# A change to a kernel

A Trainium2 kernel in raw Bass. Each change is traced through the code before it is run; then its result is given, and at the end why.

## The inputs

From the reference program:

~~~python
D_MODEL = 1024
BATCH = 1
SEQ = 256
DEPTH = 1
PLE_DIM = 256
D_POOL = 512
POOL_WINDOWS = (2, 4, 8, 16)
N_POOL_GROUPS = len(POOL_WINDOWS)
POOL_GROUP = D_POOL // N_POOL_GROUPS
D_ATTN = D_MODEL - D_POOL
N_HEADS = 8
HEAD_DIM = D_ATTN // N_HEADS
MOBA_BLOCK = 256
MOBA_TOPK = 3
Q_CHUNK = 32
NUM_BUCKETS = 32
MAX_DISTANCE = 128
D_FF = 2816
CONV_WIDTH = 3
EPS = 1e-6
D_IN = D_POOL + 3 * D_ATTN
DEPTH_2 = 2
N_MEM = 256
N_MIXERS = 3
HEAD_DIM_2 = 64
MIX_HEADS = 12
MIX_WIDTH = MIX_HEADS * HEAD_DIM_2
XA_HEADS = 4
XA_WIDTH = XA_HEADS * HEAD_DIM_2
OUT_IN = MIX_WIDTH + XA_WIDTH
ROPE_THETA = 500000.0
ROT_DIM = HEAD_DIM_2 // 4
LN_EPS = 1e-5
RMS_EPS = 1e-6
DEEPNORM_ALPHA = (2.0 * DEPTH_2) ** 0.25
DEEPNORM_BETA = (8.0 * DEPTH_2) ** -0.25
NSA_KV_HEADS = 4
NSA_GROUP = MIX_HEADS // NSA_KV_HEADS
NSA_KV_WIDTH = NSA_KV_HEADS * HEAD_DIM_2
CMP_LEN = 32
CMP_STRIDE = 16
CMP_HIDDEN = 128
SEL_BLOCK = 64
SEL_TOPK = 16
WINDOW = 512
NSA_QBLOCK = 32
MLA_Q_RANK = 256
def setup_inputs(seed=0):
    out = dict(first_inputs(seed))
    for name, value in second_inputs(seed + 1).items():
        if name != "x":
            out[name + "_2"] = value
    return out
def setup_inputs(seed=0):
    import zlib
    import numpy as np
    out = dict(_drawn_inputs(seed))
    spreads = {}
    factors = {'conv_b': 3.584,
     'nsa_cmp_pe_2': 6.227,
     'mla_q_norm_2': 8.0,
     'mla_kv_norm_2': 8.0,
     'moe_b_grp_2': 6.314,
     'moe_b_exp_2': 8.0}
    for name, (base, spread) in spreads.items():
        noise = np.random.default_rng([zlib.crc32(name.encode()), seed]).standard_normal(out[name].shape)
        drawn = base * np.exp(spread * noise) if base else spread * noise
        out[name] = __import__('jax').numpy.asarray(drawn.astype(out[name].dtype))
    for name, factor in factors.items():
        out[name] = (out[name] * factor).astype(out[name].dtype)
    return out
~~~

## The kernel

This version passes the check below. Parts that the changes do not touch are left out, as marked.

~~~python
from contextlib import ExitStack
import numpy as np
import concourse.bass as bass
from concourse import mybir
F32 = mybir.dt.float32
F32R = mybir.dt.float32r
I32 = mybir.dt.int32
ALU = mybir.AluOpType
ACT = mybir.ActivationFunctionType
AX = mybir.AxisListType
T, D = 256, 1024
KC = 8
# ... lines 13 to 28 left out
def constants():
    ident = np.eye(128, dtype=np.float32)
# ... lines 31 to 54 left out
    row = np.concatenate([inv, cnt.reshape(-1), rank])
    row = np.broadcast_to(row, (128, row.size))
# ... lines 57 to 61 left out
C_ID, C_MASK, C_COK, C_INV, C_CNT, C_RANK, C_UP, C_ONE, C_IOTA = 0, 128, 384, 414, 438, 502, 506, 634, 762
C_TWO = C_IOTA + CAP
C_ALL = C_TWO + CAP
BLOCKS = [("g", 0), ("u", 0)]
# ... lines 66 to 68 left out
NHALF = 15
class Banks:
    def __init__(self, psum, full, evac):
        self.psum, self.full_sem, self.evac_sem = psum, full, evac
        self.fills, self.drains, self.at, self.turn, self.size = [0] * 8, [0] * 8, {}, 0, {}
        self.turn_side = 0
    def plan(self, stage, n, banks, own=True):
        self.size[stage] = n
        for i in range(n):
            b = banks[i % len(banks)]
            self.at[stage, i] = (b, self.fills[b], self.drains[b])
            self.fills[b] += own
            self.drains[b] += 1
    def work(self, stage, n, own=True):
        self.plan(stage, n, [(self.turn + i) % 4 for i in range(4)], own)
        self.turn = (self.turn + n) % 4
    def side(self, stage, n):
        self.plan(stage, n, [4 + (self.turn_side + i) % 4 for i in range(4)])
        self.turn_side = (self.turn_side + n) % 4
    def ap(self, stage, i):
        return self.psum[self.at[stage, i][0]]
# ... lines 90 to 92 left out
    def full(self, stage, i):
        b, f, _ = self.at[stage, i]
        return self.full_sem[b], f + 1
    def sem_full(self, stage, i):
        return self.full_sem[self.at[stage, i][0]]
    def sem_empty(self, stage, i):
        return self.evac_sem[self.at[stage, i][0]]
    def empty(self, stage, i):
        b, _, d = self.at[stage, i]
        return self.evac_sem[b], d + 1
    def all_empty(self, stage):
        last = {}
        for i in range(self.size[stage]):
            last[self.at[stage, i][0]] = self.empty(stage, i)
        return list(last.values())
# ... lines 108 to 119 left out
def build(nc, ins, out, const, onehot, scratch):
    ctx = ExitStack()
    with ctx:
        def sb(name, shape, dt=F32):
            return ctx.enter_context(nc.sbuf_tensor(name, shape, dt))
        def sem(name):
            return ctx.enter_context(nc.semaphore(name))
# ... lines 127 to 146 left out
        s_s, s_mx, s_ex, s_nm, s_pv = (sem(f"s_{n}") for n in ("s", "mx", "ex", "nm", "pv"))
# ... lines 148 to 152 left out
        s_msq, s_mnorm, s_mrope, s_qr, s_kp = (sem(f"s_{n}") for n in ("msq", "mnorm", "mrope", "qr", "kp"))
# ... lines 154 to 158 left out
        psum = [ctx.enter_context(nc.psum_tensor(f"ps{i}", [128, 512], F32)) for i in range(8)]
        B = Banks(psum, [sem(f"s_full{i}") for i in range(8)], [sem(f"s_evac{i}") for i in range(8)])
# ... lines 161 to 174 left out
        colv = sb("colv", [128, 112])
# ... lines 176 to 188 left out
        ident = cst[:, C_ID:C_ID + 128]
# ... lines 190 to 202 left out
        PSC, QN, KN, CW, CB, NROWS = 16, 20, 22, 23, 89, 111
# ... lines 204 to 247 left out
        pm = ar(2 * 672).rearrange("p (t n) -> p t n", t=2)
        cqT = ar(2 * T).rearrange("p (c t) -> p c t", c=2)
        ckT = ar(T).rearrange("p (c t) -> p c t", c=1)
        xqT2 = ar(2 * T).rearrange("p (c t) -> p c t", c=2)
        hf_ = hT[:, :, :].rearrange("p c t -> p (c t)")
        qks = [[a.rearrange("p (t h d) -> p t h d", t=2, h=4) for a in (ar(768), hf_[:, k * 768:k * 768 + 768])]
               for k in range(2)]
        trq = [ar(64).rearrange("p (h d) -> p h d", h=4) for _ in range(4)]
        vm = ar(2 * 768).rearrange("p (t h d) -> p t h d", t=2, h=12)
        qT3 = ar(12 * T).rearrange("p (h t) -> p h t", h=12)
        kT3 = ar(12 * T).rearrange("p (h t) -> p h t", h=12)
# ... lines 259 to 274 left out
        gmax, gs, m1, m2, rk = (sm(2) for _ in range(5))
# ... lines 276 to 350 left out
        def slot_of(name):
            return slots[name_of[name] % 3]
# ... lines 353 to 355 left out
        def first_piece(name):
            return units[name_of[name]]["pieces"][0]
        def used(p, c):
            return s_pc, 2 * p + 1 + c
# ... lines 360 to 376 left out
        for stage in ("rows", "rb", "pe"):
            B.side(stage, 1)
        for stage in ("q", "k", "v"):
# ... lines 380 to 391 left out
        for stage, n in (("mk1", 1), ("h2a", 2), ("mv1", 2), ("h2b", 2)):
# ... lines 393 to 401 left out
        for stage, n in (("kc", 6), ("ks", 3), ("ch0", 1), ("ch1", 1), ("qt", 3), ("cc0", 1), ("cc1", 1), ("kt", 1), ("cs", 2),
                         ("kw", 3), ("xq", 1), ("pt", 6)):
# ... lines 404 to 406 left out
        def moe_tiles(i):
            for t in range(2):
                B.work(f"xr{i}{t}", 2)
                B.work(f"lg{i}{t}", 1)
            B.work(f"lt{i}", 1)
            B.work(f"ct{i}", 1)
            settled[f"moe{i}"] = list(B.drains)
            B.plan(f"mo{i}", 4, [4, 5, 6, 7], own=False)
# ... lines 415 to 429 stand in the diff
            jobs = []
            for p in range(heads // 2):
                for t in range(2):
                    for half in range(2):
                        j = make(2 * p + half, t)
                        j.update(t=t, half=half, pair=p0 + p)
# ... lines 436 to 445 left out
        def nsa(h, t):
            mk, w = msk(t)
            r, c, kv = 64 * (h % 2), h // 2, h // 3
            q = qT2[r:r + 64, c, t * 128:t * 128 + 128]
            return dict(
                S=[(q, ksT[r:r + 64, kv + 1 - h % 2, 0:w], w, mk),
# ... lines 452 to 456 left out
        def mla(h, t):
            mk, w = msk(t)
# ... lines 459 to 469 left out
        for jobs in attn:
            for j in jobs:
                j.update(J=count, q0=tiles[-1], todo=[(q, s) for q, sp in enumerate(j["S"]) for s in range(sp[2] // 128)])
                tiles.append(tiles[-1] + len(j["S"]))
# ... lines 474 to 476 left out
        def prob(J):
            return units_p[J // 2 % 4][:, J % 2 * 512:J % 2 * 512 + 512]
        def unit_probs(u0, nq, w):
# ... lines 480 to 485 stand in the diff
            def consumed(name):
                if name in stage_of:
                    return B.full(*stage_of[name])
                return s_cut, units[name_of[name]]["pieces"][1]
            names = list(name_of)
            def load(name, wait=True):
# ... lines 492 to 494 left out
                for dst, src in units[u]["parts"]:
                    e.dma_start(dst(slots[u % 3]), src).then_inc(s_w[u % 3], 16)
            e.dma_start(x[:, 0, :], ins["x"][0, 0:128, :]).then_inc(s_xin[0], 16)
            e.dma_start(x[:, 1, :], ins["x"][0, 128:256, :]).then_inc(s_xin[1], 16)
            e.dma_start(ident, const[:, 0:128]).then_inc(s_id, 16)
# ... lines 500 to 546 left out
            def expert_half(i, n):
                src = half_source(i, n)
                c = src.shape[1]
                dst = halves[n % NHALF].rearrange("p (c n) -> p c n", c=c)
                e.dma_start(dst, src).then_inc(s_wh[n % NHALF], 16)
            def expert_loads(i, held, after):
# ... lines 553 to 577 left out
                with e.Else():
                    for n in range(NHALF, 96):
                        kind, p = BLOCKS[(n - NHALF) // 4]
# ... lines 581 to 597 left out
        def tensor_program(e):
            def claim(stage, i):
                sem_, n = B.free(stage, i)
                if n:
                    e.wait_ge(sem_, n)
                return B.ap(stage, i)
            def await_empty(*stages):
                for stage in stages:
                    for sem_, n in B.all_empty(stage):
                        e.wait_ge(sem_, n)
# ... lines 608 to 614 left out
            def turn_cols(stage, src, c0, chunks, step=128):
                for c in range(0, chunks, 2):
                    bk = claim(stage, c // 2)
                    m = min(2, chunks - c)
                    for q in range(2 * m):
                        cc = c0 + (c + q // 2) * step
                        ins_ = e.transpose(bk[:, q * 128:q * 128 + 128], src[:, q % 2, cc:cc + 128], ident)
                    ins_.then_inc(B.sem_full(stage, c // 2))
# ... lines 623 to 659 left out
            def cut(p):
                e.wait_ge(s_cut, p + 1)
                return [a[:, 0:piece[p][2]] for a in pieces[p % 4]]
# ... lines 663 to 689 left out
            def out_proj(stage, pair, p0):
                tok3(stage, 0, pair, 512, p0)
                bks = [claim(stage, 2 + t) for t in range(2)]
                for t in range(2):
                    for j in range(4):
                        pc = cut(p0 + 4 + j)
                        for q in range(2):
                            ins_ = three(bks[t][:, :], [a[:, 2 * j + q, t * 128:t * 128 + 128] for a in pair],
                                         [a[:, q * 512:q * 512 + 512] for a in pc], j == 0 and q == 0, j == 3 and q == 1)
                        if t == 0 and j == 3 or t == 1 and j == 0:
# ... lines 700 to 710 stand in the diff
                        if u >= 2:
                            old = jobs[2 * u - 3]
                            if old["S"][0][3] is None:
# ... lines 714 to 723 stand in the diff
                        for i in (2 * u - 6, 2 * u - 5):
                            j = jobs[i]
                            bk = claim(f"t{a}", i)
                            e.wait_ge(s_nm, j["J"] + 1)
                            for o, (q, s) in enumerate(j["todo"]):
# ... lines 729 to 734 stand in the diff
                        memory_beside(1, u - 5)
                    if u >= 4:
                        two = jobs[2 * u - 8:2 * u - 6]
                        t = two[0]["t"]
                        if t == 0:
                            claim(f"o{a}", two[0]["pair"])
                        if a == 1 and u == 4:
                            await_empty("pt")
                        ob = B.ap(f"o{a}", two[0]["pair"])
                        for i in (2 * u - 8, 2 * u - 7):
                            e.wait_ge(*B.empty(f"t{a}", i))
# ... lines 746 to 757 left out
            await_empty("h1")
# ... lines 759 to 841 left out
            for kv in range(2):
                for c in range(0, 5, 2):
# ... lines 844 to 846 left out
                    for q in range(2 * m):
                        c0 = 704 + kv * 256 + (c + q // 2) * 64
# ... lines 849 to 948 left out
            def few_tokens(i, s):
# ... lines 950 to 959 left out
                def project(kind, p, bank):
                    for ab in range(2):
                        e.wait_ge(s["xb" if ab else "xa"], p + 1)
                        for ee in range(2):
                            e.wait_ge(*half_loaded(i, half_number(kind, p, ee, ab)))
                        for c in range(4):
                            for ee in range(2):
                                k = 4 * ab + c
                                o = k * 128 + ee * 64
                                ins_ = e.matmul(bank[64 * ee:64 * ee + 64, :], xgs[p % 2][:, o:o + 64],
                                                half_view(kind, p, ee, ab)[:, c, :], start=(k == 0), stop=(k == 7))
                        ins_.then_inc(s["wf"])
# ... lines 972 to 1028 left out
            def many_tokens(i, s):
# ... lines 1030 to 1046 left out
                for ex in range(16):
                    p, ee = ex // 2, ex % 2
                    for kind in "gu":
                        for ab in range(2):
                            e.wait_ge(*half_loaded(i, half_number(kind, p, ee, ab)))
# ... lines 1052 to 1073 left out
            for t in range(2):
                e.wait_ge(s_x[t], 5)
                turn_row("x4", 2 * t, t, x)
# ... lines 1077 to 1084 stand in the diff
                ins_ = e.transpose(bk[:, q * 128:q * 128 + 128], pm[:, q % 2, (q // 2) * 128:(q // 2) * 128 + 128], ident)
            ins_.then_inc(B.sem_full("cq", 0))
            bk = claim("ck", 0)
# ... lines 1088 to 1130 stand in the diff
            experts(1)
        def vector_program(e):
            own, root, hi, job_tile = Own(s_dve), Tally(), Tally(), Tally()
            def settle():
                e.wait_ge(s_dve, own.n)
            def evac(stage, i, dst, src, scale=None, full=None):
                e.wait_ge(*(full or B.full(stage, i)))
                if scale is None:
                    e.tensor_copy(dst, src).then_inc(B.sem_empty(stage, i))
                else:
                    e.tensor_scalar(dst, src, scale, None, ALU.mult).then_inc(B.sem_empty(stage, i))
            def low(stage, i, dst, src, high, scale=None):
                e.wait_ge(s_hi, hi.next())
                if scale is None:
                    e.tensor_tensor(dst, src, high.bitcast(F32), ALU.subtract).then_inc(B.sem_empty(stage, i))
                else:
                    e.scalar_tensor_tensor(dst, src, scale, high.bitcast(F32), ALU.mult,
                                           ALU.subtract).then_inc(B.sem_empty(stage, i))
            def cut(p0, p1):
                for p in range(p0, p1):
                    u, j, m = piece[p]
                    phi, plo = pieces[p % 4]
                    e.wait_ge(s_cast, p + 1)
                    e.tensor_tensor(plo[:, 0:m], slots[u % 3][:, j * m:j * m + m], phi[:, 0:m].bitcast(F32),
                                    ALU.subtract).then_inc(s_cut)
# ... lines 1156 to 1178 left out
            def add_stats(stage, i, t, hf, full):
                half = slice(hf * 512, hf * 512 + 512)
# ... lines 1181 to 1200 left out
            def rope(x1, x2, k, lo, hi_, heads, tmp, p=128):
                n = hi_ - lo
                c, s = trig[0:p, 0, k, lo:hi_], trig[0:p, 1, k, lo:hi_]
                for _ in heads:
                    c, s = c.unsqueeze(1), s.unsqueeze(1)
                c, s = c.broadcast_to([p, *heads, n]), s.broadcast_to([p, *heads, n])
                settle()
                e.tensor_tensor(tmp[0], x1, c, ALU.mult)
                e.tensor_tensor(tmp[1], x2, s, ALU.mult)
                e.tensor_tensor(tmp[2], x1, s, ALU.mult)
                own.step(e.tensor_tensor(tmp[3], x2, c, ALU.mult))
# ... lines 1212 to 1217 stand in the diff
                for u in range(n + 5):
                    if u < n:
                        ms = unit_stats(jobs[2 * u]["J"] // 2)
                        for i in (2 * u, 2 * u + 1):
                            j = jobs[i]
                            J, nq = j["J"], len(j["S"])
# ... lines 1224 to 1230 stand in the diff
                                    e.tensor_tensor_reduce(L[:, c], b[:, c], mk, 1.0, 3.0e38, ALU.add, ALU.min,
                                                           ms[:, 0, m:m + 1]).then_inc(s_mx)
                                else:
                                    e.tensor_reduce(ms[:, 0, m:m + 1], b[:, c], AX.X, ALU.min).then_inc(s_mx)
                    if 1 <= u <= n:
                        two = jobs[2 * u - 2:2 * u]
                        nq = len(two[0]["S"])
                        ms = unit_stats(two[0]["J"] // 2)
                        e.wait_ge(s_ex, tiles[two[1]["J"] + 1])
                        gates = two[0].get("gates")
                        if gates is None:
                            e.reciprocal(ms[:, 2, 0:2 * nq], ms[:, 1, 0:2 * nq]).then_inc(s_rc)
                        else:
                            own.step(e.reciprocal(ms[:, 2, 0:2 * nq], ms[:, 1, 0:2 * nq]))
# ... lines 1245 to 1250 stand in the diff
                        e.wait_ge(*B.full(f"t{a}", i))
                        if J >= 4:
                            e.wait_ge(s_pv, J - 3)
                        e.tensor_copy(Tr[J % 4][:, 0:w], B.ap(f"t{a}", i)[:, 0:w]).then_inc(B.sem_empty(f"t{a}", i))
                    if a == 0 and 4 <= u <= 7:
                        cut(first_piece("out0") + u - 4, first_piece("out0") + u - 3)
# ... lines 1257 to 1373 left out
            def gated(t, hf):
                half = slice(hf * 512, hf * 512 + 512)
# ... lines 1376 to 1395 left out
            def rope_heads(t, b0, heads):
                hh = pj[:, t, b0:b0 + heads * 64].rearrange("p (h d) -> p h d", h=heads)
# ... lines 1398 to 1480 left out
            def mixed(stage, gain_loads, p0, ahead):
                cut(p0 + ahead, p0 + 8)
                for t in range(2):
                    add_stats(stage, t, t, 0, used(p0 + 3, t))
                for t in range(2):
                    add_stats(stage, 2 + t, t, 1, (s_pc, 2 * p0 + (16 if t else 9)))
                    layer_norm(t, gain_loads)
# ... lines 1488 to 1563 left out
            def few_tokens(i, s):
# ... lines 1565 to 1584 left out
                for p in range(8):
# ... lines 1586 to 1589 left out
                    e.tensor_tensor(Lb[p % 2][:, :], Lb[p % 2][:, :], psum[1][:, :], ALU.mult).then_inc(s["hm"])
                    if p == 0:
                        for b in (2, 3):
                            e.wait_ge(s["wb"], b + 1)
                            e.tensor_copy((Tb[1], Tb[2])[b - 2][:, :], psum[4 + b][:, :]).then_inc(s["bb"])
# ... lines 1595 to 1597 left out
            def many_tokens(i, s):
                e.wait_ge(s["gh"], 1)
                e.tensor_copy(gT[0:16, :], psum[0][0:16, 0:256]).then_inc(s["mo"])
                for n in range(64):
                    e.wait_ge(s["ua"], n + 1)
                    tm = tms[n % 3]
                    e.tensor_tensor(tm, tm, psum[1 + n % 3][:, 256:512], ALU.mult).then_inc(s["uv"])
            experts(0)
            p0 = first_piece("m0")
            cut(p0, p0 + 1)
# ... lines 1608 to 1617 stand in the diff
                root.next()
            e.wait_ge(s_rstd, root.n)
            for t in range(2):
                for n, (c0, w) in enumerate(((0, 256), (256, 128))):
                    e.tensor_scalar(pm[:, t, c0:c0 + w], pm[:, t, c0:c0 + w], rsm[:, n, t:t + 1], None,
                                    ALU.mult).then_inc(s_mnorm)
            tr = [a[:, 0:16] for a in tmp4]
# ... lines 1625 to 1662 stand in the diff
            def settle():
                e.wait_ge(s_act, own.n)
            def evac(stage, i, dst, src, scale=None, full=None):
                e.wait_ge(*(full or B.full(stage, i)))
                if scale is None:
                    e.copy(dst, src).then_inc(B.sem_empty(stage, i))
                else:
                    e.mul(dst, src, scale).then_inc(B.sem_empty(stage, i))
            def high(stage, i, dst, src, scale=None, full=None):
                e.wait_ge(*(full or B.full(stage, i)))
                if scale is None:
                    e.copy(dst, src).then_inc(s_hi)
                else:
                    e.mul(dst, src, scale).then_inc(s_hi)
# ... lines 1677 to 1680 left out
            def cast(p0, p1):
                for p in range(p0, p1):
                    u, j, m = piece[p]
                    if p == 0:
                        e.wait_ge(s_first, 16)
                    elif j == (0 if u else 2):
                        e.wait_ge(s_w[u % 3], 16 * units[u]["parts_so_far"])
                    if p >= 4:
                        e.wait_ge(s_pc, 2 * (p - 4) + 2)
                    e.copy(pieces[p % 4][0][:, 0:m], slots[u % 3][:, j * m:j * m + m]).then_inc(s_cast)
            def row_squares(t):
                e.activation(z[:, t, :], x[:, t, :], ACT.Square, accum_out=sq[:, t:t + 1]).then_inc(s_sq)
            def half_squares(stage, i, t, hf):
                n = squares.next()
                e.wait_ge(*B.empty(stage, i))
                if n > 1:
# ... lines 1697 to 1702 stand in the diff
                for u in range(n + 5):
                    if u < n:
                        ms = unit_stats(jobs[2 * u]["J"] // 2)
                        for i in (2 * u, 2 * u + 1):
                            j = jobs[i]
                            J, nq = j["J"], len(j["S"])
                            P = prob(J)
                            if u >= 4:
                                e.wait_ge(*B.full(f"t{a}", i - 8))
# ... lines 1712 to 1718 stand in the diff
                        cast(first_piece("out0") + u - 3, first_piece("out0") + u - 2)
# ... lines 1720 to 1725 stand in the diff
                        e.wait_ge(*B.full(f"t{a}", i))
                        if J >= 4:
                            e.wait_ge(s_pv, J - 3)
                        e.copy(Tr[J % 4][:, 0:w], B.ap(f"t{a}", i)[:, 0:w]).then_inc(B.sem_empty(f"t{a}", i))
# ... lines 1730 to 1892 left out
            def few_tokens(i, s):
# ... lines 1894 to 1904 left out
                for p in range(8):
# ... lines 1906 to 1911 left out
                    else:
                        for b in range(2):
                            e.wait_ge(s["wb"], b + 1)
                            e.copy((Pb[2], Tb[0])[b][:, :], psum[4 + b][:, :]).then_inc(s["ba"])
# ... lines 1916 to 1920 left out
                    e.copy(Pb[p % 2][:, :], psum[1][:, :]).then_inc(s["ht"])
                keep_down(7)
            def many_tokens(i, s):
                for ex in range(16):
# ... lines 1925 to 1927 left out
                    e.copy(gbcs[ex % 2], psum[0][:, 0:256]).then_inc(s["y0"])
                    for f in range(4):
# ... lines 1930 to 1933 left out
                        e.activation(tms[n % 3], psum[1 + n % 3][:, 0:256], ACT.Silu).then_inc(s["ua"])
            experts(0)
            p0 = first_piece("m0")
            cast(p0, p0 + 2)
# ... lines 1938 to 1982 stand in the diff
            def gain(i, row):
                e.dma_start(gains[i][:, :], row.partition_broadcast(128)).then_inc(s_g[i], 16)
            def inverse_root(dst):
# ... lines 1986 to 1994 stand in the diff
                    P = unit_probs(U, nq, w)
                    e.drain()
                    e.tensor_tensor(P, P, unit_stats(U)[:, 2, 0:2 * nq].unsqueeze(2).broadcast_to([128, 2 * nq, w]),
                                    ALU.mult).then_inc(s_nm, 2)
            e.drain()
# ... lines 2000 to 2003 left out
            e.drain()
            e.memset(relx[32:33, :], 1.0).then_inc(s_relx)
            for sem_, n in B.all_empty("u"):
                e.wait_ge(sem_, n)
            e.wait_ge(s_cst, 16)
            for g in range(4):
                src = uT[:, g, :]
                for k in range(g + 1):
                    sh = 1 << k
                    dst = (pA, pB)[k % 2]
                    e.drain()
                    e.tensor_copy(dst[:, 0:sh], src[:, 0:sh])
                    e.drain()
                    e.tensor_tensor(dst[:, sh:T], src[:, sh:T], src[:, 0:T - sh], ALU.add)
                    src = dst
                e.drain()
# ... lines 2020 to 2049 left out
            for hf in range(2):
                half = slice(hf * 512, hf * 512 + 512)
# ... lines 2052 to 2081 left out
            def experts(i):
# ... lines 2083 to 2085 left out
                with e.If(n <= CAP):
                    e.wait_ge(s["pl"], 2)
                    e.wait_ge(s_gate, i + 1)
                    for t in range(2):
                        e.drain()
# ... lines 2091 to 2093 left out
                    e.drain()
                    e.sem_inc(s_join, 1)
                with e.Else():
                    for n64 in range(64):
# ... lines 2098 to 2102 left out
                        e.drain()
                        e.tensor_tensor(yes[ex % 2][:, f * 256:f * 256 + 256], tms[n64 % 3], gbcs[ex % 2],
                                        ALU.mult).then_inc(s["pl"])
                    e.drain()
# ... lines 2107 to 2111 left out
                        add_shift(4 + 2 * i, 2 + 2 * i)
            experts(0)
# ... lines 2114 to 2126 stand in the diff
            for t in range(2):
                inverse_root(rstd[:, t:t + 1])
                if t == 0:
# ... lines 2130 to 2164 left out
        return nc.dram_tensor(name, a.shape, _mybir.dt.from_np(a.dtype), kind="ExternalInput").ap()
# ... lines 2166 to 2174 left out
~~~

## The check

Each version is built for the chip and then run in the instruction-level simulator with its race detector on. The run must end, and the outputs must be finite and agree with the reference within bounds. A version can fail by a data race, a semaphore race, a deadlock, NaN or inf, wrong values, a read of memory that it has not written, or a refusal by the build. The simulator fills memory that was never written with NaN and refuses most reads of bytes that still belong to an earlier tile. The race detector takes semaphore waits and drains, with what follows from them, as order. Queue order serves between TensorE's matmuls and transposes, except in the row-tile case below; on another engine it does not order a compute instruction's write after an earlier compute instruction's read, whatever the distance. It also counts as data races, when nothing orders them, two engines on one PSUM bank and 32-partition quadrant, reads included; two matmuls from different row tiles of one tiling mode into one bank and quadrant; and two Pool instructions in which different Q7 cores both read or both write the same 16 partitions, the cores being counted from each operand's start partition. A wait on an engine's compute instruction covers its earlier compute instructions. Most reads of SBUF or PSUM bytes last written under another tensor's name are refused, padding included.

## Change 1, to the kernel above

~~~diff
--- before.py
+++ after.py
@@ -415,15 +415,14 @@
         moe_tiles(0)
         B.work("x4", 4)
         B.work("m", 4, own=False)
-        for stage, n in (("xq2", 1), ("cq", 1), ("ck", 1)):
-            B.work(stage, n)
-        for n in range(6):
-            B.work(f"mp{n}", 2)
-            if n >= 2:
-                B.work(f"mt{n - 2}", 2)
-        for n in (4, 5):
-            B.work(f"mt{n}", 2)
+        for stage, n in (("cq", 1), ("ck", 1)):
+            B.side(stage, n)
+        for stage in ("mp0", "mp1", "mp2", "mp3", "mt0", "mt1"):
+            B.work(stage, 2)
         attention_tiles(2, 32, 8)
+        for stage in ("mt2", "mt3", "mp4", "mp5", "mt4", "mt5"):
+            B.plan(stage, 2, [2, 3])
+        B.plan("xq2", 1, [2])
         B.work("ob", 4, own=False)
         moe_tiles(1)
         def pair_jobs(heads, make, p0=0):
@@ -480,6 +479,10 @@
             return units_p[u0 % 4][:, :].rearrange("p (m s) -> p m s", m=2 * nq)[:, :, 0:w]
         def unit_stats(u0):
             return mrs[u0 % 4]
+        def scores(a, u, half):
+            if a == 2 and u < 12:
+                return psum[u % 2][:, half * 256:half * 256 + 256]
+            return psum[2 * ((u + (a == 2)) % 2) + half]
         def sync_program(e):
             stage_of = {"mk0": ("kv0", 0), "mv0": ("kv0", 1), "mk1": ("mk1", 0), "mv1": ("mv1", 1), "ple": ("ple", 3),
                         "cmp": ("ch1", 0), "uq": ("mp4", 1), "ukv": ("mp5", 1)}
@@ -700,11 +703,54 @@
                             ins_.then_inc(s_pc, 1)
                         elif t == 1:
                             ins_.then_inc(s_pc, 2)
+            wq_ = slot_of("uq")[:, 0:2304].rearrange("p (c n) -> p c n", c=2)
+            wk_ = slot_of("ukv")[:, 0:1536]
+            def project(n):
+                part, kind = n // 2, n % 2
+                for t in range(2):
+                    bk = claim(f"mp{n}", t)
+                    if kind == 0:
+                        for k in range(2):
+                            ins_ = e.matmul(bk[:, 0:384], cqT[:, k, t * 128:t * 128 + 128],
+                                            wq_[:, k, part * 384:part * 384 + 384], start=(k == 0), stop=(k == 1))
+                    else:
+                        ins_ = e.matmul(bk[:, :], ckT[:, 0, t * 128:t * 128 + 128], wk_[:, part * 512:part * 512 + 512],
+                                        start=True, stop=True)
+                    ins_.then_inc(B.sem_full(f"mp{n}", t))
+            def turn_heads(n):
+                part, kind = n // 2, n % 2
+                src = qks[kind][part % 2]
+                if kind == 0:
+                    e.wait_ge(s_qr, 2 * part + 2)
+                else:
+                    await_empty(f"mp{n}")
+                    e.wait_ge(s_kp, 2 * part + 2)
+                for hh in range(2):
+                    bk = claim(f"mt{n}", hh)
+                    for q in range(4):
+                        h, t = 2 * hh + q // 2, q % 2
+                        ins_ = e.transpose(bk[0:96, q * 128:q * 128 + 128], src[:, t, h, :], ident)
+                    ins_.then_inc(B.sem_full(f"mt{n}", hh))
             def attention(a):
                 jobs = attn[a]
                 n = len(jobs) // 2
                 for b in range(4):
                     e.wait_ge(B.evac_sem[b], settled[a][b])
+                def beside(u):
+                    if u == 1:
+                        turn_heads(2)
+                    elif u == 2:
+                        turn_heads(3)
+                    elif u == 3:
+                        project(4)
+                    elif u == 4:
+                        project(5)
+                    elif u == 5:
+                        turn_heads(4)
+                    elif u == 6:
+                        turn_heads(5)
+                    elif u == 7:
+                        turn_cols("xq2", pm, 416, 2)
                 for u in range(n + 4):
                     if u < n:
                         two = jobs[2 * u:2 * u + 2]
@@ -714,10 +760,16 @@
                                 e.wait_ge(s_ex, tiles[old["J"] + 1])
                             else:
                                 e.wait_ge(s_mx, tiles[old["J"] + 1])
+                        if a == 2 and u == 4:
+                            await_empty("mt2", "mt3")
+                        if a == 2 and u == 8:
+                            await_empty("mt4", "mt5")
+                        if a == 2 and u == 12:
+                            await_empty("xq2")
                         for q in range(len(two[0]["S"])):
                             for j in two:
                                 lq, kk, w, mk = j["S"][q]
-                                ins_ = e.matmul(psum[2 * (u % 2) + j["half"]][:, q * 256:q * 256 + w], lq, kk,
+                                ins_ = e.matmul(scores(a, u, j["half"])[:, q * 256:q * 256 + w], lq, kk,
                                                 start=True, stop=True)
                         ins_.then_inc(s_s, 2)
                     if 3 <= u <= n + 2:
@@ -729,6 +781,8 @@
                                 c = q * 256 + s * 128
                                 ins_ = e.transpose(bk[:, o * 128:o * 128 + 128], prob(j["J"])[:, c:c + 128], ident)
                             ins_.then_inc(B.sem_full(f"t{a}", i))
+                    if a == 2:
+                        beside(u)
                     if a == 0 and u < 4:
                         memory_beside(0, u)
                     if a == 0 and 5 <= u < 9:
@@ -1077,8 +1131,6 @@
             await_empty("x4")
             tok3("m", 0, h1, 512, first_piece("m0"))
             tok3("m", 2, h1, 160, first_piece("m1"))
-            await_empty("m")
-            turn_cols("xq2", pm, 416, 2)
             bk = claim("cq", 0)
             e.wait_ge(s_mnorm, 4)
             for q in range(4):
@@ -1088,43 +1140,15 @@
             for q in range(2):
                 ins_ = e.transpose(bk[:, q * 128:q * 128 + 128], pm[:, q, 256:384], ident)
             ins_.then_inc(B.sem_full("ck", 0))
-            wq_ = slot_of("uq")[:, 0:2304].rearrange("p (c n) -> p c n", c=2)
-            wk_ = slot_of("ukv")[:, 0:1536]
-            def project(n):
-                part, kind = n // 2, n % 2
-                for t in range(2):
-                    bk = claim(f"mp{n}", t)
-                    if kind == 0:
-                        for k in range(2):
-                            ins_ = e.matmul(bk[:, 0:384], cqT[:, k, t * 128:t * 128 + 128],
-                                            wq_[:, k, part * 384:part * 384 + 384], start=(k == 0), stop=(k == 1))
-                    else:
-                        ins_ = e.matmul(bk[:, :], ckT[:, 0, t * 128:t * 128 + 128], wk_[:, part * 512:part * 512 + 512],
-                                        start=True, stop=True)
-                    ins_.then_inc(B.sem_full(f"mp{n}", t))
-            def turn_heads(n):
-                part, kind = n // 2, n % 2
-                src = qks[kind][part % 2]
-                if kind == 0:
-                    e.wait_ge(s_qr, 2 * part + 2)
-                else:
-                    await_empty(f"mp{n}")
-                    e.wait_ge(s_kp, 2 * part + 2)
-                for hh in range(2):
-                    bk = claim(f"mt{n}", hh)
-                    for q in range(4):
-                        h, t = 2 * hh + q // 2, q % 2
-                        ins_ = e.transpose(bk[0:96, q * 128:q * 128 + 128], src[:, t, h, :], ident)
-                    ins_.then_inc(B.sem_full(f"mt{n}", hh))
             e.wait_ge(*loaded("uq"))
             e.wait_ge(*loaded("ukv"))
             await_empty("cq", "ck")
-            for n in range(6):
+            for n in range(4):
                 project(n)
-                if n >= 2:
-                    turn_heads(n - 2)
-            turn_heads(4)
-            turn_heads(5)
+            for n in range(2):
+                turn_heads(n)
+            for i in (2, 3):
+                e.wait_ge(*B.empty("m", i))
             attention(2)
             await_empty("o2")
             out_proj("ob", (yTr, hTr), first_piece("ob0"))
@@ -1212,6 +1236,37 @@
                 settle()
                 own.step(e.tensor_tensor(x1, tmp[0], tmp[1], ALU.subtract))
                 return e.tensor_tensor(x2, tmp[2], tmp[3], ALU.add)
+            def second_queries(part):
+                if part == 2:
+                    e.wait_ge(*B.full("mt0", 1))
+                n = 2 * part
+                evac(f"mp{n}", 1, qks[0][part % 2][:, 1, :, :],
+                     B.ap(f"mp{n}", 1)[:, 0:384].rearrange("p (h d) -> p h d", h=4))
+            def rope_queries(part):
+                qk = qks[0][part % 2]
+                for t in range(2):
+                    e.wait_ge(*B.empty(f"mp{2 * part}", t))
+                    rope(qk[:, t, :, 64:80], qk[:, t, :, 80:96], t, 8, 24, [4], trq).then_inc(s_qr)
+                    e.wait_ge(s_qr, 2 * part + t + 1)
+            def turned_heads(n):
+                part, kind = n // 2, n % 2
+                dst, h0 = (qT3, kT3)[kind], 4 * part + 2
+                evac(f"mt{n}", 1, dst[0:96, h0:h0 + 2, :], B.ap(f"mt{n}", 1)[0:96, :].rearrange("p (h t) -> p h t", h=2),
+                     None if kind else -float(96.0 ** -0.5))
+            def latent_beside(u):
+                if u == 0:
+                    rope_queries(1)
+                elif u == 1:
+                    turned_heads(2)
+                elif u == 2:
+                    turned_heads(3)
+                elif u == 3:
+                    second_queries(2)
+                    rope_queries(2)
+                elif u == 5:
+                    turned_heads(4)
+                elif u == 6:
+                    turned_heads(5)
             def attention(a, out_dst):
                 jobs = attn[a]
                 n = len(jobs) // 2
@@ -1224,7 +1279,7 @@
                             e.wait_ge(s_s, J + 1)
                             if u >= 4:
                                 e.wait_ge(*B.full(f"t{a}", i - 8))
-                            b, L = psum[2 * (u % 2) + j["half"]], prob(J)
+                            b, L = scores(a, u, j["half"]), prob(J)
                             for q, (lq, kk, w, mk) in enumerate(j["S"]):
                                 c, m = slice(q * 256, q * 256 + w), j["half"] * nq + q
                                 if mk is not None:
@@ -1245,6 +1300,8 @@
                             settle()
                             r4 = ms[:, 2, :].rearrange("p (h q) -> p h q", h=2)
                             e.tensor_tensor(r4, r4, gates, ALU.mult).then_inc(s_rc)
+                    if a == 2:
+                        latent_beside(u)
                     if 3 <= u <= n + 2:
                         i = 2 * u - 5
                         J, w = jobs[i]["J"], 128 * len(jobs[i]["todo"])
@@ -1608,10 +1665,9 @@
             for t in range(2):
                 turned_low("x4", 2 * t, t, (hTr, yTr))
             cut(p0 + 1, p0 + 4)
-            for n, (c0, w) in enumerate(((0, 512), (512, 160))):
-                p0 = first_piece(f"m{n}")
-                cut(p0 + 4, p0 + 8)
-                evac("m", 2 * n + 1, pm[:, 1, c0:c0 + w], B.ap("m", 2 * n + 1)[:, 0:w], None, used(p0 + 3, 1))
+            p0 = first_piece("m0")
+            cut(p0 + 4, p0 + 8)
+            evac("m", 1, pm[:, 1, 0:512], B.ap("m", 1)[:, 0:512], None, used(p0 + 3, 1))
             e.wait_ge(s_msq, 4)
             for n, w in enumerate((256, 128)):
                 e.tensor_scalar(rsm[:, n, :], sqm[:, n, :], 1.0 / w, 1e-6, ALU.mult, ALU.add).then_inc(s_var)
@@ -1625,38 +1681,21 @@
             for t in range(2):
                 rope(pm[:, t, 384:400], pm[:, t, 400:416], t, 8, 24, [], tr).then_inc(s_mrope)
                 e.wait_ge(s_mrope, t + 1)
+            p0 = first_piece("m1")
+            cut(p0 + 4, p0 + 6)
+            evac("m", 3, pm[:, 1, 512:672], B.ap("m", 3)[:, 0:160], None, used(p0 + 3, 1))
             e.wait_ge(*B.full("cq", 0))
             for c in range(2):
                 ins_ = e.tensor_scalar(cqT[:, c, :], B.ap("cq", 0)[:, c * 256:c * 256 + 256], colv[:, QN + c:QN + c + 1],
                                        None, ALU.mult)
             ins_.then_inc(B.sem_empty("cq", 0))
-            evac("ck", 0, ckT[:, 0, :], B.ap("ck", 0)[:, 0:256], colv[:, KN:KN + 1])
-            def project(n):
-                part, kind = n // 2, n % 2
-                if kind:
-                    return
-                qk = qks[0][part % 2]
-                if part == 2:
-                    e.wait_ge(*B.full("mt0", 1))
-                evac(f"mp{n}", 1, qk[:, 1, :, :], B.ap(f"mp{n}", 1)[:, 0:384].rearrange("p (h d) -> p h d", h=4))
-                for t in range(2):
-                    e.wait_ge(*B.empty(f"mp{n}", t))
-                    ins_ = rope(qk[:, t, :, 64:80], qk[:, t, :, 80:96], t, 8, 24, [4], trq)
-                    ins_.then_inc(s_qr)
-                    e.wait_ge(s_qr, 2 * part + t + 1)
-            def turned_heads(n):
-                part, kind = n // 2, n % 2
-                dst, h0 = (qT3, kT3)[kind], 4 * part + 2
-                evac(f"mt{n}", 1, dst[0:96, h0:h0 + 2, :], B.ap(f"mt{n}", 1)[0:96, :].rearrange("p (h t) -> p h t", h=2),
-                     None if kind else -float(96.0 ** -0.5))
-            for n in range(6):
-                project(n)
-                if n >= 2:
-                    turned_heads(n - 2)
-            turned_heads(4)
-            turned_heads(5)
+            second_queries(0)
+            rope_queries(0)
+            second_queries(1)
+            turned_heads(0)
+            turned_heads(1)
             attention(2, 0)
-            mixed("ob", 5, first_piece("ob0"), 4)
+            mixed("ob", 5, first_piece("ob0"), 2)
             experts(1)
         def scalar_program(e):
             own, squares = Own(s_act), Tally()
@@ -1697,6 +1736,41 @@
                     e.wait_ge(s_ssq, n - 1)
                 e.activation(Lb[0][:, :], z[:, t, hf * 512:hf * 512 + 512], ACT.Square,
                              accum_out=ss4[:, t, hf:hf + 1]).then_inc(s_ssq)
+            def first_queries(part):
+                if part == 2:
+                    e.wait_ge(*B.full("mt0", 1))
+                n = 2 * part
+                evac(f"mp{n}", 0, qks[0][part % 2][:, 0, :, :],
+                     B.ap(f"mp{n}", 0)[:, 0:384].rearrange("p (h d) -> p h d", h=4))
+            def keys_and_values(part):
+                if part == 2:
+                    e.wait_ge(*B.full("mt1", 1))
+                n = 2 * part + 1
+                for t in range(2):
+                    e.wait_ge(*B.full(f"mp{n}", t))
+                    b4 = B.ap(f"mp{n}", t)[:, :].rearrange("p (h d) -> p h d", h=4)
+                    e.copy(qks[1][part % 2][:, t, :, 0:64], b4[:, :, 0:64])
+                    e.copy(vm[:, t, 4 * part:4 * part + 4, :], b4[:, :, 64:128]).then_inc(B.sem_empty(f"mp{n}", t))
+            def turned_heads(n):
+                part, kind = n // 2, n % 2
+                dst, h0 = (qT3, kT3)[kind], 4 * part
+                evac(f"mt{n}", 0, dst[0:96, h0:h0 + 2, :], B.ap(f"mt{n}", 0)[0:96, :].rearrange("p (h t) -> p h t", h=2),
+                     None if kind else -float(96.0 ** -0.5))
+            def latent_beside(u):
+                if u == 1:
+                    turned_heads(2)
+                elif u == 2:
+                    turned_heads(3)
+                elif u == 3:
+                    first_queries(2)
+                elif u == 4:
+                    keys_and_values(2)
+                elif u == 5:
+                    turned_heads(4)
+                elif u == 6:
+                    turned_heads(5)
+                elif u == 7:
+                    evac("xq2", 0, xqT2, B.ap("xq2", 0)[:, :].rearrange("p (c t) -> p c t", c=2), -0.125)
             def attention(a, out_dst):
                 jobs = attn[a]
                 n = len(jobs) // 2
@@ -1712,7 +1786,7 @@
                             for q, (lq, kk, w, mk) in enumerate(j["S"]):
                                 c, m = slice(q * 256, q * 256 + w), j["half"] * nq + q
                                 e.wait_ge(s_mx, j["q0"] + q + 1)
-                                src = psum[2 * (u % 2) + j["half"]] if mk is None else P
+                                src = scores(a, u, j["half"]) if mk is None else P
                                 e.activation(P[:, c], src[:, c], ACT.Exp, bias=ms[:, 0, m:m + 1], scale=-1.0,
                                              accum_out=ms[:, 1, m:m + 1]).then_inc(s_ex)
                     if a == 0 and 3 <= u <= 6:
@@ -1720,6 +1794,8 @@
                     if a == 0 and u in (4, 9):
                         i = u // 9
                         evac("kv0", i, (mv if i else mkT)[:, 0, :, :], B.ap("kv0", i)[:, :].rearrange("p (c t) -> p c t", c=2))
+                    if a == 2:
+                        latent_beside(u)
                     if 3 <= u <= n + 2:
                         i = 2 * u - 6
                         J, w = jobs[i]["J"], 128 * len(jobs[i]["todo"])
@@ -1938,45 +2014,29 @@
             for t in range(2):
                 turned_high("x4", 2 * t, t, hTr)
             cast(p0 + 2, p0 + 4)
-            for n, (c0, w) in enumerate(((0, 512), (512, 160))):
-                p0 = first_piece(f"m{n}")
-                cast(p0 + 4, p0 + 8)
-                evac("m", 2 * n, pm[:, 0, c0:c0 + w], B.ap("m", 2 * n)[:, 0:w], None, used(p0 + 3, 0))
-            for sem_, n in B.all_empty("m"):
-                e.wait_ge(sem_, n)
+            p0 = first_piece("m0")
+            cast(p0 + 4, p0 + 8)
+            evac("m", 0, pm[:, 0, 0:512], B.ap("m", 0)[:, 0:512], None, used(p0 + 3, 0))
+            for i in range(2):
+                e.wait_ge(*B.empty("m", i))
             for t in range(2):
                 for n, (c0, w) in enumerate(((0, 256), (256, 128))):
                     if t or n:
                         e.wait_ge(s_msq, 2 * t + n)
                     e.activation(Lb[0][:, 0:w], pm[:, t, c0:c0 + w], ACT.Square, accum_out=sqm[:, n, t:t + 1]).then_inc(s_msq)
-            evac("xq2", 0, xqT2, B.ap("xq2", 0)[:, :].rearrange("p (c t) -> p c t", c=2), -0.125)
-            def project(n):
-                part, kind = n // 2, n % 2
-                qk = qks[kind][part % 2]
-                if part == 2:
-                    e.wait_ge(*B.full(f"mt{n - 4}", 1))
-                if kind == 0:
-                    evac(f"mp{n}", 0, qk[:, 0, :, :], B.ap(f"mp{n}", 0)[:, 0:384].rearrange("p (h d) -> p h d", h=4))
-                    return
-                for t in range(2):
-                    e.wait_ge(*B.full(f"mp{n}", t))
-                    b4 = B.ap(f"mp{n}", t)[:, :].rearrange("p (h d) -> p h d", h=4)
-                    e.copy(qk[:, t, :, 0:64], b4[:, :, 0:64])
-                    e.copy(vm[:, t, 4 * part:4 * part + 4, :], b4[:, :, 64:128]).then_inc(B.sem_empty(f"mp{n}", t))
-            def turned_heads(n):
-                part, kind = n // 2, n % 2
-                dst, h0 = (qT3, kT3)[kind], 4 * part
-                evac(f"mt{n}", 0, dst[0:96, h0:h0 + 2, :], B.ap(f"mt{n}", 0)[0:96, :].rearrange("p (h t) -> p h t", h=2),
-                     None if kind else -float(96.0 ** -0.5))
-            for n in range(6):
-                project(n)
-                if n >= 2:
-                    turned_heads(n - 2)
-            turned_heads(4)
-            turned_heads(5)
+            p0 = first_piece("m1")
+            cast(p0 + 4, p0 + 6)
+            evac("m", 2, pm[:, 0, 512:672], B.ap("m", 2)[:, 0:160], None, used(p0 + 3, 0))
+            evac("ck", 0, ckT[:, 0, :], B.ap("ck", 0)[:, 0:256], colv[:, KN:KN + 1])
+            first_queries(0)
+            keys_and_values(0)
+            first_queries(1)
+            keys_and_values(1)
+            turned_heads(0)
+            turned_heads(1)
             attention(2, 0)
             p0 = first_piece("ob0")
-            cast(p0 + 4, p0 + 8)
+            cast(p0 + 2, p0 + 8)
             experts(1)
         def pool_program(e):
             root = Tally()
@@ -1986,9 +2046,20 @@
                 e.wait_ge(s_var, root.next())
                 e.drain()
                 e.tensor_tensor(dst, dst, half_pow[:, 0:dst.shape[-1]], ALU.pow).then_inc(s_rstd)
+            def rope_keys(part):
+                if part == 1:
+                    e.wait_ge(*used(first_piece("m1") + 3, 1))
+                for t in range(2):
+                    if part == 2:
+                        e.wait_ge(*B.full("mt1", 1))
+                    e.drain()
+                    e.tensor_copy(qks[1][part % 2][:, t, :, 64:96],
+                                  pm[:, t, 384:416].unsqueeze(1).broadcast_to([128, 4, 32])).then_inc(s_kp)
             def attention(a):
                 jobs = attn[a]
                 for u in range(len(jobs) // 2):
+                    if a == 2 and u == 2:
+                        rope_keys(2)
                     j = jobs[2 * u]
                     U, nq, w = j["J"] // 2, len(j["S"]), j["S"][0][2]
                     e.wait_ge(s_rc, U + 1)
@@ -2114,13 +2185,8 @@
             for n in range(2):
                 inverse_root(rsm[:, n, :])
             e.wait_ge(s_mrope, 2)
-            for part in range(3):
-                for t in range(2):
-                    if part == 2:
-                        e.wait_ge(*B.full("mt1", 1))
-                    e.drain()
-                    e.tensor_copy(qks[1][part % 2][:, t, :, 64:96],
-                                  pm[:, t, 384:416].unsqueeze(1).broadcast_to([128, 4, 32])).then_inc(s_kp)
+            for part in range(2):
+                rope_keys(part)
             attention(2)
             e.wait_ge(s_pv, 80)
             norm_gains(1, 0)
~~~

### Trace

1. The hunks in diff order.
 - Bank plan: `cq`, `ck` move to side banks 4-7. `mp0..mp3`, `mt0`, `mt1` stay on banks 0-3. `mt2, mt3, mp4, mp5, mt4, mt5` go on `[2, 3]` after `attention_tiles(2, 32, 8)`, and `xq2` on `[2]`.
 - `scores(a, u, half)`: for a=2, u<12 both halves share bank `u % 2`; for u≥12 the bank pair is shifted.
 - Tensor: `project`/`turn_heads` move up, `beside(u)` and three `await_empty` are added, the tail is shortened, `await_empty("m")` goes.
 - Vector: `second_queries`, `rope_queries`, `turned_heads`, `latent_beside`; evacuation of `m` 3 later; cuts split 2 + 6.
 - Scalar: the matching half, with `ck` now evacuated here.
 - Pool: `rope_keys`, part 2 at u=2 of attention(2).

2. Plan order against issue order. On banks 2 and 3 the plan is mt2, mt3, mp4, mp5, mt4, mt5, then xq2 on bank 2. `beside` issues u=1 `turn_heads(2)`, 2 `turn_heads(3)`, 3 `project(4)`, 4 `project(5)`, 5 and 6 `turn_heads(4)`, `(5)`, 7 `turn_cols("xq2", ...)`. The two orders agree, so each `full` count names its own fill. Each `claim` waits for the previous drain of that bank. Evacuations of bank 3 are vector, vector, vector, scalar (mp5, t=1), vector, vector. Can two engines' increments of `evac_sem[3]` meet? Each follows a fill whose claim waited for the earlier increment, so they are ordered.

3. Score banks. 12 MLA heads give units 0..11 and 4 memory heads give 12..15, which fits the 32 in `attention_tiles(2, 32, 8)`. Unit 0 writes within bank 0's columns 0:256 and 256:512, unit 1 bank 1, unit 2 bank 0 again. Before unit 2, TensorE waits on `jobs[1]`, the second job of unit 0, through `s_mx` or `s_ex`. Unit 11 uses bank 1. Unit 12 has `2 * ((12 + 1) % 2)` = 2, so banks 2, 3, after `await_empty("xq2")` for bank 2 and `await_empty("mt4", "mt5")` at u=8 for bank 3. Unit 13 uses banks 0, 1 and waits on `jobs[23]`, in unit 11, whose count also covers unit 10. Units 14 and 15 wait on 12 and 13, which held the same pairs.

4. Do two halves in one bank break anything? Each matmul is `start=True, stop=True`, so nothing accumulates across. The PSUM page of the Trainium skill says `first_mm` clears bits, not data, so the second leaves columns 0:256 intact. Row tiles: MLA operands come from `qT3`/`kT3`, filled at `dst[0:96, ...]` for every head, so both halves share one row placement. Memory heads, which may alternate 64-row halves, start at unit 12 with a bank per half. `s_s` rises by 2 only after both matmuls, so VectorE does not read half 0 during half 1. A ScalarE read of the same bank would need `mk is None`; `mla` takes `mk, w = msk(t)`, whose body is left out, but the same `msk` feeds the masked branch and a two-tile causal mask suits 256 tokens.

5. Operand readiness in attention(2). Heads 0-3 need mt0, mt1, planned before `attention_tiles(2, ...)`; the `settled[2]` wait on banks 0-3 covers them if that list is taken there, as the moe one is. Unit 4 (heads 4, 5) follows `await_empty("mt2", "mt3")`; unit 8 (heads 8, 9) follows mt4, mt5. Values: part 2 of `vm` is written by scalar at u=4, `turn_heads(5)` awaits mp5 at u=6, and heads 8-9 reach the value matmul at u=12. All closed.

6. Could the interleave deadlock? At u=1 TensorE waits `s_qr` 4; VectorE gives 3 and 4 at u=0 in `rope_queries(1)`, after both mp2 evacuations, which precede attention. At u=2 it waits `s_kp` 4, from Pool before its attention. At u=3 `project(4)` claims after mt3's evacuations at u=2. At u=4 `project(5)` needs mp4 drained, done by vector and scalar at u=3. At u=5 `s_qr` 6 comes from `rope_queries(2)` at u=3; at u=6 `s_kp` 6 comes from Pool before unit 2, which needs `s_rc` of units 0 and 1 and `B.full("mt1", 1)`. Each TensorE wait looks to an equal or earlier trip whose partner needs only work issued before. No cycle appears.

7. Aliasing of `hT`. `qks[k][1]` is `hf_[:, k * 768:...]`, the bytes of `hTr` that `tok3("m", 2, h1, ...)` reads. Pool used to write after all `m` evacuations; now `s_mrope` can precede that of `m` 2 and 3. May `rope_keys(1)` overwrite operands? The new `e.wait_ge(*used(first_piece("m1") + 3, 1))` waits for the last token-half of the last m1 piece. The scalar and vector writes follow mp2/mp3 fills, issued after m on TensorE. At the other end, attention output landing in `hTr` first completes for pair 0 at u=5, after mt2 and mt3 are known empty at u=4.

8. `qks[..][0]` for part 2: queries wait `B.full("mt0", 1)`, keys wait `B.full("mt1", 1)` on scalar and on Pool. `trq` reuse: each rope is followed by a wait on its `s_qr`.

9. `pm`. `xq2` reads columns 416:672 for both t. Columns 512:672 are guarded by the two `B.empty("m", i)` waits; 416:512 through `s_mnorm`, since vector evacuated m1 and waited on scalar's `s_msq`. Vector's rope on 384:416 also follows `s_msq` 4, and scalar waits for m 0 and 1 before squaring.

10. Weight pieces. Scalar casts m1+4 and +5, vector cuts the same two; later both take `first_piece("ob0") + 2` to +8. The halves match if ob0 follows m1, as the old 4 + 4 split implies. The uq and ukv slots are held until fulls of ("mp4", 1) and ("mp5", 1), whose indices still name the last readers.

11. `ck` on ScalarE: `e.mul(dst, src, scale)` now gets `colv[:, KN:KN + 1]`. The ScalarE page of the Trainium skill allows a per-partition pointer scale, and PSUM input is legal. Vector's earlier work on `colv` is ordered through `s_mnorm`, TensorE and `B.full("ck", 0)`. `await_empty("cq", "ck")` then guards `ckT`.

12. Longer lives: pm, cqT, ckT, qks and trq now live inside attention(2). Whether expert half loads share those bytes depends on lines left out (`expert_loads`, `halves`); nothing printed shows it.

13. Weighing: no fault follows from printed lines. The riskiest new access is Pool's early write into `hT`, closed by the `used(... + 3, 1)` wait; after it the shared score bank, closed by `u < 12` and the `s_mx` wait. The residual risk is the unseen arena overlap. The forecast is a pass.

Verdict before the run: it passes the check (chance of passing: 73 in 100).

### Result

The version passed the check.

## Why change 1 passed

A near version failed with a data race:

~~~text
PsumBankConflict: PSUM bank conflict (core 0): PE WRITE(ps1) and the earlier DVE READ(ps1) both use PSUM bank 1, partitions 0-31, and nothing orders them: the earlier instruction is DVE instruction #817 and engine PE is only synchronized with DVE instructions through #814.
[cut]
~~~

From that version to this one:

~~~diff
--- before.py
+++ after.py
@@ -483,5 +483,5 @@
             if a == 2 and u < 12:
                 return psum[u % 2][:, half * 256:half * 256 + 256]
-            return psum[2 * (u % 2) + half]
+            return psum[2 * ((u + (a == 2)) % 2) + half]
         def sync_program(e):
             stage_of = {"mk0": ("kv0", 0), "mv0": ("kv0", 1), "mk1": ("mk1", 0), "mv1": ("mv1", 1), "ple": ("ple", 3),
~~~

The weakest place is the switch at unit 12, where `scores` stops putting both halves in one bank. For `a == 2` and `u < 12`, unit 10 uses bank 0 and unit 11 bank 1. Against reads of earlier scores TensorE guards a fill only with `old = jobs[2 * u - 3]`, which lies in unit `u - 2`; at `u = 12` that is `jobs[21]`, in unit 10. Nothing makes TensorE wait for VectorE's reads of unit 11 in bank 1.

The line that keeps it right is `return psum[2 * ((u + (a == 2)) % 2) + half]`. Unit 12 gets banks 2 and 3, freed by `await_empty("xq2")` and `await_empty("mt4", "mt5")`. Unit 13 gets banks 0 and 1 after waiting on `jobs[23]`, in unit 11; that count covers unit 10 too.

The near version's `2 * (u % 2) + half` gave unit 12 banks 0 and 1. Its message names a PE write and a DVE read of `ps1`, with PE synchronized only through DVE #814 while the read is #817: likely unit 12's half 1 against a unit 11 read. The rule, in the message and on the PSUM page alike, is that two engines on one bank and quadrant need an order. Before this change every unit used the pair `2 * (u % 2)`, so waiting on unit `u - 2` was enough.

The trace in hindsight. The forecast was right. Step 3 decided it: it put unit 12 on banks 2 and 3, and unit 13 on banks 0 and 1 behind `jobs[23]` in unit 11, which is the point the near version breaks. Step 13 ranked the shared score bank second, behind Pool's write into `hT`, and its reason is incomplete: the near version also has `u < 12` and the `s_mx` wait, so at the switch it is the shifted pair that closes it. Steps rested on left-out lines: 2 (`free`), 4 (the MLA mask and memory-head rows), 5 (`settled[2]`), 7 (where attention output lands), 10 (piece order) and 12 (arena overlap). The simulator pass settles those doubts for its checker on this schedule; a chip was not run.

To carry over. When a loop switches its bank assignment partway, list for each unit around the switch the last unit that used each bank, and check that the wait, here on unit `u - 2`, reaches that unit.
